# A change to a kernel

A Trainium2 kernel in raw Bass. Each change is traced through the code before it is run; then its result is given, and at the end why.

## The inputs

From the reference program:

~~~python
D_MODEL = 1024
BATCH = 1
SEQ = 1024
DEPTH = 2
CHUNK = 64
N_META = 16
N_A_LAYERS = DEPTH // 2
N_B_LAYERS = DEPTH - N_A_LAYERS
GDN_HEADS = 8
GDN_HEAD_DIM = 128
GDN_WIDTH = GDN_HEADS * GDN_HEAD_DIM
CONV_WIDTH = 4
SB_HEADS = 16
SB_HEAD_DIM = 64
SB_WIDTH = SB_HEADS * SB_HEAD_DIM
SB_BLOCK = 128
D_FF = -(-(8 * D_MODEL) // (3 * 256)) * 256
GDN_IN_COLS = 4 * GDN_WIDTH + 2 * GDN_HEADS
EPS = 1e-6
kernel_name = "yoco_gdn_stickbreaking_hybrid"
_drawn_inputs = setup_inputs
def setup_inputs(seed: int = 0) -> dict:
    key = jax.random.key(seed)
    ks = jax.random.split(key, 20)
    f32 = jnp.float32
    dense = lambda k, shape, fan_in: jax.random.normal(k, shape, f32) * (fan_in ** -0.5)
    gain = lambda k, shape: 1.0 + 0.02 * jax.random.normal(k, shape, f32)
    dt = jnp.exp(jax.random.uniform(ks[5], (N_A_LAYERS, GDN_HEADS), f32, math.log(1e-3), math.log(1e-1)))
    return {
        "x": jax.random.normal(ks[0], (BATCH, SEQ, D_MODEL), f32),
        "meta_tokens": jax.random.normal(ks[1], (N_META, D_MODEL), f32),
        "gdn_norm_g": gain(ks[2], (N_A_LAYERS, D_MODEL)),
        "gdn_w_in": dense(ks[3], (N_A_LAYERS, D_MODEL, GDN_IN_COLS), D_MODEL),
        "gdn_conv_w": dense(ks[4], (N_A_LAYERS, CONV_WIDTH, 3 * GDN_WIDTH), CONV_WIDTH),
        "gdn_a_log": jnp.log(jax.random.uniform(ks[6], (N_A_LAYERS, GDN_HEADS), f32, 1.0, 16.0)),
        "gdn_dt_bias": dt + jnp.log(-jnp.expm1(-dt)),
        "gdn_onorm_g": gain(ks[7], (N_A_LAYERS, GDN_HEAD_DIM)),
        "gdn_w_out": dense(ks[8], (N_A_LAYERS, GDN_WIDTH, D_MODEL), GDN_WIDTH),
        "kv_norm_g": gain(ks[9], (D_MODEL,)),
        "w_kv": dense(ks[10], (D_MODEL, 2 * SB_WIDTH), D_MODEL),
        "sb_norm_g": gain(ks[11], (N_B_LAYERS, D_MODEL)),
        "sb_w_q": dense(ks[12], (N_B_LAYERS, D_MODEL, SB_WIDTH), D_MODEL),
        "sb_w_o": dense(ks[13], (N_B_LAYERS, SB_WIDTH, D_MODEL), SB_WIDTH),
        "ffn_norm_g": gain(ks[14], (DEPTH, D_MODEL)),
        "ffn_w_gate_up": dense(ks[15], (DEPTH, D_MODEL, 2 * D_FF), D_MODEL),
        "ffn_w_down": dense(ks[16], (DEPTH, D_FF, D_MODEL), D_FF),
        "final_norm_g": gain(ks[17], (D_MODEL,)),
    }
def setup_inputs(seed=0):
    import zlib
    import numpy as np
    out = dict(_drawn_inputs(seed))
    spreads = {}
    factors = {'gdn_onorm_g': 4.438,
     'kv_norm_g': 5.395,
     'sb_norm_g': 8.0,
     'ffn_norm_g': 3.021,
     'final_norm_g': 2.872}
    for name, (base, spread) in spreads.items():
        noise = np.random.default_rng([zlib.crc32(name.encode()), seed]).standard_normal(out[name].shape)
        drawn = base * np.exp(spread * noise) if base else spread * noise
        out[name] = __import__('jax').numpy.asarray(drawn.astype(out[name].dtype))
    for name, factor in factors.items():
        out[name] = (out[name] * factor).astype(out[name].dtype)
    return out
~~~

## The kernel

This version passes the check below. Parts that the changes do not touch are left out, as marked.

~~~python
import concourse.bass as bass
from concourse import mybir
from contextlib import ExitStack
F32 = mybir.dt.float32
F32R = mybir.dt.float32r
BF16 = mybir.dt.bfloat16
ALU = mybir.AluOpType
ACT = mybir.ActivationFunctionType
D = 1024
KT = D // 128
SEQ = 1024
META = 16
L = SEQ + META
# ... lines 14 to 19 left out
GW = HG * C
LEVELS = 7
BELOW = [(2, 4, 26, 2), (4, 8, 13, 4), (8, 16, 6, 8), (16, 32, 3, 16), (32, 40, 2, 32)]
WIDTH = [52, 52, 48, 48, 64]
TXW = 2 * C + 256
NEG = -1e30
LOG_EXP = "natural_log_exp_and_others"
QB = SEQ // 128
PAIRS = 8
ALL_CH = [(0, 348), (348, 346), (694, 346)]
# ... lines 30 to 35 stand in the diff
        self.job0 = prev.job0 + prev.jobs if prev else 0
        self.mm0 = prev.mm0 + prev.mm if prev else 0
        self.mm = (jobs if mm_jobs is None else mm_jobs) * self.nch
        self.slot0 = [prev.slot0[s] + prev.used(s) for s in range(6)] if prev else [0] * 6
    def used(self, s):
        return len(range(s, self.jobs, self.ring)) if s < self.ring else 0
P_IN = Phase(32, 4, ALL_CH, None)
P_GO = Phase(8, 4, ALL_CH, P_IN)
P_F0 = Phase(6 * FG, 6, ALL_CH, P_GO, 4 * FG)
P_KV = Phase(16, 4, ALL_CH, P_F0)
P_Q = Phase(8, 4, SEQ_CH, P_KV)
P_O = Phase(8, 4, SEQ_CH, P_Q)
P_F1 = Phase(6 * FG, 6, SEQ_CH, P_O, 4 * FG)
# ... lines 49 to 51 left out
def level_blocks(b):
    full = C // (2 * b)
    rest = C - full * 2 * b
    return ([(0, full, 2 * b)] if full else []) + ([(full * 2 * b, 1, rest)] if rest else [])
# ... lines 56 to 71 left out
            n += 1
        if u in V_SLOT and j < PAIRS - 1:
            no["V", j + 1, V_SLOT[u]] = n
            n += 1
    return no
TURN_NO = turn_numbers()
def last_turn(U):
    return TURN_NO["P", U, len(TURNS[UNITS[U % NU][1]]) - 1]
def z_place(U):
    u = U % NU
# ... lines 82 to 88 stand in the diff
    ds = bass.ds
    s_in = nc.dram_tensor("s_in", (NC, 128, 32 * C), F32).ap()
    s_kh = nc.dram_tensor("s_kh", (8, 128, L), F32).ap()
    s_kl = nc.dram_tensor("s_kl", (8, 128, L), F32).ap()
    s_dv = nc.dram_tensor("s_dv", (8, 128, L), F32).ap()
    s_g = nc.dram_tensor("s_g", (NC, 8, C), F32).ap()
    s_qh = nc.dram_tensor("s_qh", (8, 128, SEQ), F32).ap()
    s_ql = nc.dram_tensor("s_ql", (8, 128, SEQ), F32).ap()
    s_in_w = s_in.rearrange("c p (t j) -> t p c j", t=32)
    w_in = gdn_w_in[0].rearrange("(k p) n -> p k n", p=128)
# ... lines 99 to 105 left out
    with ctx:
# ... lines 107 to 110 left out
        hT = keep("hT", [128, KT, L])
# ... lines 112 to 118 left out
        with ExitStack() as a:
# ... lines 120 to 140 left out
            WL45 = [over_x(f"WL{s}", [128, D], F32R) for s in (4, 5)]
            WH45 = [over_x(f"WH{s}", [128, D], F32R) for s in (4, 5)]
            gact = over_x("gact", [128, L])
            aact = over_x("aact", [128, L])
            AH = over_x("AH", [128, 2, L], F32R)
            AL = over_x("AL", [128, 2, L], F32R)
# ... lines 147 to 254 left out
        WL = [keep(f"WL{s}", [128, D], F32R) for s in range(4)] + WL45
        WH = [keep(f"WH{s}", [128, D], F32R) for s in range(4)] + WH45
        YH = keep("YH", [128, KT, L], F32R)
        YL = keep("YL", [128, KT, L], F32R)
        PS = ctx.enter_context(nc.psum_tensor("PS", [128, 8, 512], F32))
        raw_in = [sem(f"raw_in{s}") for s in range(6)]
        w_gain, w_hi, w_lo, mm_chunk, taken, d_mm, d_add = (sem(n) for n in (
            "w_gain", "w_hi", "w_lo", "mm_chunk", "taken", "d_mm", "d_add"))
        y_hi, y_lo, sq_r, acc_r, ss_r, ssln, r_r = (sem(n) for n in (
            "y_hi", "y_lo", "sq_r", "acc_r", "ss_r", "ssln", "r_r"))
# ... lines 265 to 274 left out
        gate_r, silu_g, gate_2, act_a, act_h, act_l = (sem(n) for n in (
            "gate_r", "silu_g", "gate_2", "act_a", "act_h", "act_l"))
        o_out = [sem(f"o_out{i}") for i in range(4)]
        block = ctx.enter_context(nc.Block())
        SQ0 = {P_GO: 0, P_F0: 24, P_O: 27}
        ACC0 = {P_GO: 0, P_F0: 21, P_O: 30}
        R0 = {P_GO: 0, P_F0: 3, P_O: 6}
        SQ_END, R_END = 43, 8
        Y0 = {"x": 0, P_GO: 9, P_F0: 19, P_O: 22}
# ... lines 284 to 291 left out
        def lower(t, v):
            first, step, count, width = BELOW[v]
            lead = max(0, first + width - step)
            return t[..., lead:lead + step * count].rearrange(("p (m w) -> p m w" if len(t.shape) == 2 else "p h (m w) -> p h m w"),
                                                              w=step)[..., first - lead:first - lead + width]
# ... lines 297 to 334 left out
        PLACE = {P_GO: {lc: i for i, lc in enumerate(GO_ORDER)},
# ... lines 336 to 341 left out
        def _(sp):
# ... lines 343 to 401 left out
            def plain(ph, first):
                for l in range(first, ph.jobs):
                    sp.wait_ge(mm_chunk, ph.mm0 + ph.nch * (l - 3))
                    weight(ph, l)
            def gate_up(ph, layer, s, col):
                sp.dma_start(slot3(raw[s]), w_gu[layer][:, :, ds(col, 128)]).then_inc(raw_in[s], 16)
            def down_rows(layer, s, row):
                sp.dma_start(raw[s][:, :], w_dn[layer][ds(row, 1)].rearrange("a p n -> p (a n)")).then_inc(raw_in[s], 16)
            def ffn(ph, layer, before):
                nch, DU = ph.nch, 8 * ph.nch
                d0 = 24 * FG * layer
                for s, col in ((0, 0), (1, FF), (2, 128), (3, FF + 128)):
                    sp.wait_ge(mm_chunk, before.mm0 + before.nch * (before.jobs - 3 + s))
                    gate_up(ph, layer, s, col)
                sp.wait_ge(mm_chunk, ph.mm0)
                gate_up(ph, layer, 4, 256)
                down_rows(layer, 5, 0)
                sp.wait_ge(mm_chunk, ph.mm0 + nch)
                down_rows(layer, 0, 1)
                def group(g, last):
                    for s, col in ((1, FF), (2, 128), (3, FF + 128), (4, 256)):
                        sp.wait_ge(mm_chunk, g * (4 * nch) + (ph.mm0 + nch * (s + 1) - 4 * nch))
                        if s == 4 and last:
                            down_rows(layer, 4, g * 2)
                        else:
                            gate_up(ph, layer, s, g * 256 + col)
                    sp.wait_ge(d_mm, g * DU + d0)
                    if last:
                        down_rows(layer, 5, g * 2 + 1)
                    else:
                        down_rows(layer, 5, g * 2)
                        down_rows(layer, 0, g * 2 + 1)
                with sp.Fori(1, FG - 1) as g:
                    group(g, False)
                group(FG - 1, True)
# ... lines 437 to 442 left out
            ffn(P_F0, 0, P_GO)
            sp.wait_ge(d_mm, 24 * (FG - 1))
# ... lines 445 to 452 left out
            def load_pair(j):
                KL, KH, QS = keys_of(j)
                for b in range(2):
                    head = slice(64 * b, 64 * b + 64)
                    for half in range(2):
                        rows = slice(64 * half, 64 * half + 64)
                        sp.dma_start(KL[b][rows, :].bitcast(F32), s_kl[j, head]).then_inc(t_load[b], 16)
                        sp.dma_start(QS[b][rows, :].bitcast(F32), (s_qh, s_ql)[half][j, head]).then_inc(t_load[b], 16)
# ... lines 461 to 487 left out
            for t in range(QB):
# ... lines 489 to 495 left out
        def _(pool):
# ... lines 497 to 537 left out
            for i in ON_POOL:
                t0, n, _ = TILES[i]
                pool.wait_ge(y_hi, i + 1)
                pool.tensor_tensor(YL[:, :, t0:t0 + n], hT[:, :, t0:t0 + n], YH[:, :, t0:t0 + n].bitcast(F32),
                                   ALU.subtract).then_inc(y_lp, 1)
            def squares(h, g):
                pool.wait_ge(c_load, 16 * (h + 1))
                if h:
                    pool.wait_ge(cs["ss"][g], h)
                src = Xqk[:, :, :].rearrange("p (w h) j -> p w h j", w=2)[:, :, HG * g:HG * g + HG, :]
                pool.tensor_tensor(sq[g][:, :, :].rearrange("p w (h j) -> p w h j", h=HG), src, src,
                                   ALU.mult).then_inc(cs["sq"][g], 1)
            for j, (h, s) in enumerate(IN_JOBS):
# ... lines 551 to 553 left out
                if j == 27:
                    squares(0, 0)
                    squares(0, 1)
# ... lines 557 to 603 left out
            for c in range(-1, NC + 1):
# ... lines 605 to 616 left out
                if head and h:
                    squares(h, 0)
# ... lines 619 to 625 left out
                if head and h:
                    squares(h, 1)
# ... lines 628 to 639 left out
            def accumulate(ph):
                for l in range(1, ph.jobs):
                    for ch, (t0, n) in enumerate(ph.chunks):
                        pool.wait_ge(sq_r, SQ0[ph] + ph.nch * l + ch + 1)
                        pool.tensor_tensor(sqa[:, t0:t0 + n], sqa[:, t0:t0 + n], sqt[:, 0:n], ALU.add).then_inc(acc_r, 1)
            def ffn(ph, layer):
                nch, chs = ph.nch, ph.chunks
                t00 = chs[0][0]
                a0 = 6 * FG * layer
                with pool.Fori(0, FG) as g:
                    for t in range(2):
                        for ch, (t0, n) in enumerate(chs):
                            o = slice(t0 - t00, t0 - t00 + n)
                            pool.wait_ge(silu_g, g * (2 * nch) + (a0 + nch * t + ch + 1))
# ... lines 654 to 663 stand in the diff
                if l // 8 != 1:
                    pool.dma_start((s_kh, None, s_qh)[l // 8][m], partH[b][:, 0:n].bitcast(F32)).then_inc(stored[b], 16)
                    pool.dma_start((s_kl, None, s_ql)[l // 8][m], partL[b][:, 0:n].bitcast(F32)).then_inc(stored[b], 16)
                else:
                    pool.dma_start(s_dv[m], partL[b][:, :].bitcast(F32)).then_inc(stored[b], 16)
            for l in range(23):
                store(l)
                if l == 19:
                    pool.memset(dV0[:, 0:8, 64:192], 0.0).then_inc(t_zero, 1)
                    pool.memset(dV0[:, 8, :], 0.0).then_inc(t_zero, 1)
# ... lines 674 to 684 left out
        def _(act):
            def hi(s, count):
                act.wait_ge(raw_in[s], count)
                act.activation(WH[s][:, :], raw[s][:, :], ACT.Copy).then_inc(w_hi, 1)
            def hi_scaled(s, count):
                act.wait_ge(w_gain, count)
                act.activation(WH[s][:, :], raw[s][:, :], ACT.Copy).then_inc(w_hi, 1)
# ... lines 692 to 704 left out
            for i, (t0, n, _) in enumerate(TILES):
                act.wait_ge(x_tr, 2 * i + (1 if i < 2 else 3))
                act.activation(hT[:, 0:4, t0:t0 + n], PS[:, 4 + 2 * (i % 2), :].rearrange("p (k n) -> p k n", k=4)[:, :, 0:n],
                               ACT.Copy).then_inc(x_cpa, 1)
                if i == 3:
                    hi_scaled(0, 1)
                act.wait_ge(x_cpa, i + 1)
                act.wait_ge(x_cpv, i + 1)
                act.activation(YH[:, :, t0:t0 + n], hT[:, :, t0:t0 + n], ACT.Copy).then_inc(y_hi, 1)
                if i == 5:
                    hi_scaled(1, 2)
            for i, (t0, n, t) in enumerate(TILES):
# ... lines 717 to 723 left out
            hi_scaled(2, 3)
# ... lines 725 to 730 left out
            hi_scaled(3, 4)
            def in_job(j):
# ... lines 733 to 740 left out
                if j + 4 < len(IN_JOBS):
                    hi_scaled(j % 4, j + 5)
# ... lines 743 to 803 left out
            def result(t, g):
                act.wait_ge(cs["op"][g], t + 1)
                if t:
                    act.wait_ge(cs["oss"][g], t)
                    act.wait_ge(cs["on"][g], 2 * t)
                act.activation(osq[g][:, :], PS[:, 4 + g + 2 * (t == NC - 1), 0:GW], ACT.Square).then_inc(cs["oc"][g], 1)
                act.activation(o[g][:, :], PS[:, 4 + g + 2 * (t == NC - 1), 0:GW], ACT.Copy).then_inc(cs["oc"][g], 1)
# ... lines 811 to 817 left out
            def high(ch, g):
                t0, n = ALL_CH[ch]
# ... lines 820 to 825 left out
            for c in range(-1, NC + 1):
# ... lines 827 to 848 left out
                if tail:
                    result(t, 1)
                if head:
                    masked(h, 1)
                if tail:
                    result(t, 0)
# ... lines 855 to 893 left out
            def residual(ph, nxt):
# ... lines 895 to 897 left out
                for l in range(ph.jobs):
                    for ch, (t0, n) in enumerate(ph.chunks):
# ... lines 900 to 903 left out
                        act.activation(dst, hT[:, l, t0:t0 + n], ACT.Square).then_inc(sq_r, 1)
# ... lines 905 to 907 left out
                for ch, (t0, n) in enumerate(ph.chunks):
                    rsqrt(rs[:, t0:t0 + n], PS[:, 2 * ph.nch + ch % 2, 0:n], R0[ph] + ch)
                hi(3, 16 * (nxt.slot0[3] + 1))
            def ffn(ph, layer):
                nch, chs = ph.nch, ph.chunks
                t00 = chs[0][0]
                W = chs[-1][0] + chs[-1][1] - t00
                DU = 8 * nch
                d0 = 24 * FG * layer
                a0 = 6 * FG * layer
                def silu(g, t):
                    for ch, (t0, n) in enumerate(chs):
                        o = slice(t0 - t00, t0 - t00 + n)
                        act.wait_ge(gate_r, g * (2 * nch) + (a0 + nch * t + ch + 1))
                        act.activation(gact[:, o], gact[:, o], ACT.Silu).then_inc(silu_g, 1)
                def high(g, t):
                    act.wait_ge(act_a, g * (2 * nch) + (a0 + nch * (t + 1)))
                    act.wait_ge(d_mm, g * DU + d0)
                    act.activation(AH[:, t, 0:W], aact[:, 0:W], ACT.Copy).then_inc(act_h, 1)
# ... lines 927 to 941 left out
                with act.Fori(0, FG - 1) as g:
                    body(g, True)
                body(FG - 1, False)
                return high
            residual(P_GO, P_F0)
            last_high = ffn(P_F0, 0)
            hi_scaled(0, 33)
            hi_scaled(1, 34)
            last_high(FG - 1, 1)
            act.preload_act_table_set(LOG_EXP)
            for ch, (t0, n) in enumerate(ALL_CH):
                act.wait_ge(d_add, 24 * (FG - 1) + 8 * (ch + 1))
                act.activation(YH[:, :, t0:t0 + n], hT[:, :, t0:t0 + n], ACT.Copy).then_inc(y_hi, 1)
                if ch == 2:
                    act.wait_ge(ss_r, R0[P_F0] + 1)
# ... lines 957 to 963 stand in the diff
                b, n = l % 2, L if l < 16 else SEQ
                if l // 8 == 1:
                    return
                done = TAKEN0[P_KV] + 3 * (l + 1) if l < 16 else TAKEN0[P_Q] + 2 * (l - 15)
                act.wait_ge(taken, done)
                if l > 1:
                    act.wait_ge(stored[b], stored_by(l - 2))
                act.activation(partH[b][:, 0:n], obuf[:, b, 0:n], ACT.Copy).then_inc(t_hi, 1)
            for l in range(23):
                high_part(l)
                if l < 20:
                    hi_scaled(l % 4, 32 + l + 5)
# ... lines 976 to 1033 left out
            def result(ch):
                act.wait_ge(t_ot, 4 * PAIRS - 2 * ch)
                act.activation(XH[:, PAIRS - 1, META + 512 * ch:META + 512 * ch + 512], oT[:, 512 * ch:512 * ch + 512],
                               ACT.Copy).then_inc(t_oh, 1)
            result(1)
            result(0)
            residual(P_O, P_F1)
            last_high = ffn(P_F1, 1)
            last_high(FG - 1, 1)
            act.preload_act_table_set(LOG_EXP)
            for t in range(QB):
# ... lines 1045 to 1054 left out
        def _(dve):
            def lo(s, count):
                dve.wait_ge(w_hi, count)
                dve.tensor_tensor(WL[s][:, :], raw[s][:, :], WH[s][:, :].bitcast(F32), ALU.subtract).then_inc(w_lo, 1)
# ... lines 1059 to 1062 left out
            def low(i):
                t0, n, _ = TILES[i]
                dve.wait_ge(y_hi, i + 1)
                dve.tensor_tensor(YL[:, :, t0:t0 + n], hT[:, :, t0:t0 + n], YH[:, :, t0:t0 + n].bitcast(F32),
                                  ALU.subtract).then_inc(y_lo, 1)
            for i, (t0, n, _) in enumerate(TILES):
                dve.wait_ge(x_tr, 2 * i + (2 if i < 2 else 4))
                dve.tensor_copy(hT[:, 4:8, t0:t0 + n],
# ... lines 1071 to 1088 left out
            dve.sem_inc(y_lo, len(ON_POOL))
            dve.tensor_tensor(pick[:, :], ident[:, 0:16], ident[:, 32:48], ALU.add).then_inc(p_cp, 1)
            dve.wait_ge(p_cp, 3)
            dve.tensor_tensor(pick[:, :], pick[:, :], ident[:, 64:80], ALU.add).then_inc(p_cp, 1)
# ... lines 1093 to 1096 left out
            dve.tensor_tensor(pick[:, :], pick[:, :], ident[:, 96:112], ALU.add).then_inc(p_cp, 1)
# ... lines 1098 to 1108 left out
            def decay_rows(ch):
                t0, n = ALL_CH[ch]
                dve.wait_ge(ab_mm, ch + 1)
                dve.tensor_tensor(abT[:, t0:t0 + n], PS[:, 6 + ch % 2, 0:n], rsA[:, t0:t0 + n], ALU.mult).then_inc(ab_cp, 1)
            def in_job(j):
# ... lines 1114 to 1121 left out
                for ch, (t0, n) in enumerate(ALL_CH):
# ... lines 1123 to 1125 left out
                if s < 3:
# ... lines 1127 to 1130 left out
                    for i in range(4):
# ... lines 1132 to 1134 left out
                        else:
                            dve.wait_ge(conv, 4 * j + i)
                            y = dve.scalar_tensor_tensor(cac[:, :], cin[:, i:i + L], w, cac[:, :], ALU.mult, ALU.add)
# ... lines 1138 to 1164 left out
            dve.tensor_tensor(t80[0][:, :, :], a3, dtb[:, :].unsqueeze(1).broadcast_to([C, NC, 8]), ALU.add).then_inc(sml, 1)
# ... lines 1166 to 1171 left out
            dve.tensor_tensor(t80[0][:, :, :], t80[0][:, :, :], t80[1][:, :, :], ALU.add).then_inc(sml, 1)
            dve.tensor_scalar(t80[2][:, :, :], t80[2][:, :, :], 1.0, None, ALU.add).then_inc(sml, 1)
# ... lines 1174 to 1187 left out
            def differences(h, g):
# ... lines 1189 to 1192 left out
                for i in range(HG):
                    dve.scalar_tensor_tensor(dec[g][:, i * C:(i + 1) * C], gBc[0:C, HG * g + i, :],
                                             sm[:, h, HG * g + i:HG * g + i + 1], negm[:, :], ALU.subtract, ALU.add)
                dve.tensor_tensor(kdx[g][:, :].unsqueeze(2), gBc[0:C, HG * g:HG * g + HG, C - 1:C],
                                  sm[:, h, HG * g:HG * g + HG].unsqueeze(2), ALU.subtract).then_inc(cs["dm"][g], 1)
# ... lines 1198 to 1220 left out
            def first_m(h, g):
                dve.wait_ge(cs["ft"][g], h + 1)
                ps3 = by_head(PS[0:C, 2 * g + 1, 0:GW])
                dve.tensor_tensor(split(by_head(MB[g][:, :])[:, :, 0:52], 0), lower(ps3, 0),
                                  lower(ident[0:C, 0:C], 0).unsqueeze(1).broadcast_to([C, HG, 26, 2]), ALU.add).then_inc(cs["mh"][g], 1)
                dve.tensor_tensor(by_head(M[g][:, :]), ps3,
                                  ident[0:C, 0:C].unsqueeze(1).broadcast_to([C, HG, C]), ALU.add).then_inc(cs["u"][g], 1)
            def add_u(c, v, g):
                dve.wait_ge(cs["xu"][g], 6 * c + v + 1)
                if v < 5:
                    dst = upper(by_head(M[g][:, :]), v)
                    y = split(by_head(PS[0:C, 2 * g + 1, 0:4 * WIDTH[v]]), v)
                    if v < 3:
# ... lines 1234 to 1236 left out
                        dve.tensor_tensor(new, y[:, :, 1:2 * n:2, :], old, ALU.add).then_inc(cs["mh"][g], 1)
                        dve.wait_ge(cs["mh"][g], 4 * c + v + 2)
                    dve.tensor_tensor(dst, y, dst, ALU.add).then_inc(cs["u"][g], 1)
                else:
                    dst = by_head(U[c % 2][g][0:64, :])[:, :, 64:C]
                    dve.tensor_tensor(dst, by_head(PS[0:64, 2 * g, 0:160]), dst, ALU.add).then_inc(cs["uf"][g], 1)
            def residue(t, g):
# ... lines 1244 to 1247 left out
                dve.tensor_tensor(Ru[g][:, :], V[t % 2][g][:, :], PS[0:C, 4 + g + 2 * (t == NC - 1), :], ALU.subtract).then_inc(cs["r"][g], 1)
# ... lines 1249 to 1253 left out
            def state(t, g):
                dve.wait_ge(cs["sp"][g], t + 1)
                dve.wait_ge(cs["sm2"][g], t + 1)
                dve.tensor_tensor(S[g][:, :], PS[:, 6 + g, :], S[g][:, :], ALU.add).then_inc(cs["snew"][g], 1)
# ... lines 1258 to 1265 left out
            def low(ch, g):
                t0, n = ALL_CH[ch]
                dve.wait_ge(x_hi, 2 * ch + g + 1)
                dve.tensor_tensor(XL[:, HG * g:HG * g + HG, t0:t0 + n], onx[:, HG * g:HG * g + HG, t0:t0 + n],
                                  XH[:, HG * g:HG * g + HG, t0:t0 + n].bitcast(F32), ALU.subtract).then_inc(x_lo, 1)
            for c in range(-1, NC + 1):
# ... lines 1272 to 1276 left out
                if c == NC:
                    lo(2, P_GO.job0 + 3)
                    lo(3, P_GO.job0 + 4)
# ... lines 1280 to 1329 left out
                if c == NC - 1:
                    lo(0, P_GO.job0 + 1)
                    lo(1, P_GO.job0 + 2)
# ... lines 1333 to 1339 left out
            def residual(ph, col, yc):
                if ph is P_O:
                    for s in (2, 3):
                        lo(s, ph.job0 + s + 1)
                t00, t01 = ph.chunks[0][0], ph.chunks[-1][0] + ph.chunks[-1][1]
                def add(l, ch):
                    t0, n = ph.chunks[ch]
                    dve.wait_ge(mm_chunk, ph.mm0 + PLACE[ph][l, ch] + 1)
                    dst = hT[:, l, t0:t0 + n]
                    dve.tensor_tensor(dst, PS[:, ph.nch * (l % 2) + ch, 0:n], dst, ALU.add).then_inc(taken, 1)
                if ph is P_GO:
                    for l, ch in GO_ORDER[0:6]:
                        add(l, ch)
                for l in range(ph.jobs):
                    g = pvec[:, col + l:col + l + 1]
                    for ch, (t0, n) in enumerate(ph.chunks):
                        dst = hT[:, l, t0:t0 + n]
                        if l > 1 or ph is P_O:
                            add(l, ch)
                        if l == ph.jobs - 1:
                            dve.wait_ge(taken, TAKEN0[ph] + ph.nch * l + ch + 1)
                            dve.tensor_scalar(YH[:, l, t0:t0 + n], dst, g, None, ALU.mult).then_inc(y_hi, 1)
                            dve.wait_ge(y_hi, yc + l + ch + 1)
                            dve.scalar_tensor_tensor(YL[:, l, t0:t0 + n], dst, g, YH[:, l, t0:t0 + n].bitcast(F32),
                                                     ALU.mult, ALU.subtract).then_inc(y_lo, 1)
                    if l < ph.jobs - 1:
                        dve.wait_ge(taken, TAKEN0[ph] + max(PLACE[ph][l, ch] for ch in range(ph.nch)) + 1)
                        dve.tensor_scalar(YH[:, l, t00:t01], hT[:, l, t00:t01], g, None, ALU.mult).then_inc(y_hi, 1)
                        dve.wait_ge(y_hi, yc + l + 1)
                        dve.scalar_tensor_tensor(YL[:, l, t00:t01], hT[:, l, t00:t01], g, YH[:, l, t00:t01].bitcast(F32),
                                                 ALU.mult, ALU.subtract).then_inc(y_lo, 1)
                    if l:
                        lo((l - 1) % 4, ph.job0 + l + 4)
                lo(3, ph.job0 + ph.jobs + 4)
            def ffn(ph, layer):
                nch, chs = ph.nch, ph.chunks
                t00 = chs[0][0]
                W = chs[-1][0] + chs[-1][1] - t00
                DU = 8 * nch
                d0 = 24 * FG * layer
                a0 = 6 * FG * layer
                banks = down_banks(nch)
                def gate(g, t):
                    dve.wait_ge(act_a, g * (2 * nch) + (a0 + nch * t))
                    for ch, (t0, n) in enumerate(chs):
                        o = slice(t0 - t00, t0 - t00 + n)
                        dve.wait_ge(mm_chunk, g * (4 * nch) + (ph.mm0 + 2 * nch * t + ch + 1))
                        dve.tensor_tensor(gact[:, o], PS[:, ch, 0:n], rs[:, t0:t0 + n], ALU.mult).then_inc(gate_r, 1)
                def up(g, t):
                    dve.wait_ge(act_h, g * 2 + (t + 2 * FG * layer))
                    dve.wait_ge(act_l, g * 2 + (t + 2 * FG * layer))
                    for ch, (t0, n) in enumerate(chs):
                        o = slice(t0 - t00, t0 - t00 + n)
                        dve.wait_ge(gate_2, g * (2 * nch) + (a0 + nch * t + ch + 1))
                        dve.wait_ge(mm_chunk, g * (4 * nch) + (ph.mm0 + nch * (2 * t + 1) + ch + 1))
                        dve.tensor_tensor(aact[:, o], PS[:, nch + ch, 0:n], gact[:, o], ALU.mult).then_inc(act_a, 1)
                    dve.wait_ge(act_h, g * 2 + (t + 1 + 2 * FG * layer))
                    dve.wait_ge(act_a, g * (2 * nch) + (a0 + nch * (t + 1)))
                    dve.tensor_tensor(AL[:, t, 0:W], aact[:, 0:W], AH[:, t, 0:W].bitcast(F32), ALU.subtract).then_inc(act_l, 1)
                def add(g, u, banks=banks):
                    ch, m = u // 8, u % 8
                    t0, n = chs[ch]
                    dve.wait_ge(d_mm, g * DU + (d0 + u + 1))
                    if u == 0:
                        dve.wait_ge(d_add, g * DU + d0)
                    dst = hT[:, m, t0:t0 + n]
                    dve.tensor_tensor(dst, PS[:, banks[u % len(banks)], 0:n], dst, ALU.add).then_inc(d_add, 1)
                def body(g):
                    j = ph.job0 + 1
# ... lines 1409 to 1417 left out
                    for u in range(DU):
                        add(g, u)
                    lo(4, g * 6 + (j + 10))
                for ch in range(nch):
                    dve.wait_ge(r_r, R0[P_O if layer else P_GO] + ch + 1)
                gate(0, 0)
                lo(4, ph.job0 + 5)
                with dve.Fori(0, FG - 1) as g:
                    body(g)
                g = FG - 1
                up(g, 0)
                lo(5, ph.job0 + 6 * g + 6)
                if not layer:
                    gain(0, KVN, 16 * (P_KV.slot0[0] + 1))
                gate(g, 1)
                if not layer:
                    lo(0, P_KV.job0 + 1)
                    gain(1, KVN, 16 * (P_KV.slot0[1] + 1))
                up(g, 1)
# ... lines 1437 to 1455 stand in the diff
                for i, w in enumerate((4, 2, 1)):
                    dve.wait_ge(acc_r, a + i)
                    dve.tensor_tensor(sqb[:, b, 0:w, 0:n], sqb[:, b, 0:w, 0:n], sqb[:, b, w:2 * w, 0:n], ALU.add).then_inc(acc_r, 1)
            def scan(U):
                n = z_place(U)[1]
                dve.wait_ge(t_kp, U + 1)
                P = P_of(U)[:, 0:n][:, ::-1]
                dve.tensor_tensor_scan(P, P, P, 1.0, ALU.mult, ALU.bypass).then_inc(t_p, 1)
            def low_part(l):
                m, b, n = l % 8, l % 2, L if l < 16 else SEQ
                x = obuf[:, b, 0:n]
                if l > 1:
                    dve.wait_ge(stored[b], stored_by(l - 2))
                if l // 8 == 1:
                    dve.wait_ge(taken, TAKEN0[P_KV] + 3 * (l + 1))
                    d = partL[b][:, :].bitcast(F32)
                    dve.tensor_tensor(d[:, 1:L], x[:, 0:L - 1], x[:, 1:L], ALU.subtract)
                    dve.tensor_scalar(d[:, 0:1], x[:, 0:1], -1.0, None, ALU.mult)
                    dve.tensor_copy(bias[:, m, 0, :], x[:, 0:SEQ].rearrange("p (i q) -> p i q", q=128)[:, :, 127])
                    dve.tensor_copy(bias[:, m, 1, :], x[:, META:L].rearrange("p (i q) -> p i q", q=128)[:, :, 127]).then_inc(t_lo, 1)
                else:
# ... lines 1477 to 1485 stand in the diff
                    if l == P_KV.jobs + P_Q.jobs - 1:
                        scan(0)
                        scan(1)
                    if l > 1:
                        dve.wait_ge(t_lo, l - 1)
                    else:
                        dve.wait_ge(stored[b], 16 * 16)
                    for ch, (t0, n) in enumerate(ph.chunks):
                        o0 = t0 - ph.chunks[0][0]
                        if l == 0:
                            dve.wait_ge(r_r, R0[P_F0] + ch + 1)
                        dve.wait_ge(mm_chunk, ph.mm0 + ph.nch * m + ch + 1)
                        bank = ph.nch * b + ch if ph is P_KV else q_bank(m, ch)
                        dve.tensor_tensor(obuf[:, b, o0:o0 + n], PS[:, bank, 0:n], rs[:, t0:t0 + n],
# ... lines 1500 to 1502 left out
                    if l + 3 < P_KV.jobs + P_Q.jobs:
                        lo((l + 3) % 4, P_KV.job0 + l + 4)
# ... lines 1505 to 1507 left out
            residual(P_GO, FN, Y0[P_GO])
            ffn(P_F0, 0)
            project()
            def outputs(j, ch):
# ... lines 1512 to 1516 left out
                for w, (q0, q1) in enumerate(((0, 96), (96, 128))):
                    v = bias[:, j, w, 4 * ch:4 * ch + 4].unsqueeze(2).broadcast_to([128, 4, q1 - q0])
                    dve.tensor_tensor(dst[:, :, q0:q1], src[:, :, q0:q1], v, ALU.add).then_inc(t_ot, 1)
            def pair_result(j):
                dve.wait_ge(t_oh, j + 1)
                dve.tensor_tensor(XL[:, j, META:L], oT[:, :], XH[:, j, META:L].bitcast(F32), ALU.subtract).then_inc(t_ol, 1)
            for unit in range(2, PAIRS * NU):
# ... lines 1524 to 1528 left out
                    pair_result(j - 1)
                if j and u in (1, 2):
                    outputs(j - 1, 2 - u)
                if j == PAIRS - 1 and u in (8, 10):
                    lo(u // 2 - 4, P_O.job0 + u // 2 - 3)
            for ch in (1, 0):
                outputs(PAIRS - 1, ch)
                dve.wait_ge(t_oh, PAIRS + 1 - ch)
                cols = slice(META + 512 * ch, META + 512 * ch + 512)
                dve.tensor_tensor(XL[:, PAIRS - 1, cols], oT[:, 512 * ch:512 * ch + 512], XH[:, PAIRS - 1, cols].bitcast(F32),
# ... lines 1539 to 1545 stand in the diff
            def chunk(s, bank, t0, n, hi=YH, low=YL, late=None):
                for k in range(KT):
                    if late and k == KT - 1:
                        pe.wait_ge(*late)
                    wh, wl = WH[s][:, 128 * k:128 * k + 128], WL[s][:, 128 * k:128 * k + 128]
                    xh, xl = hi[:, k, t0:t0 + n], low[:, k, t0:t0 + n]
                    pe.matmul(PS[:, bank, 0:n], wl, xh, start=(k == 0), stop=False)
                    pe.matmul(PS[:, bank, 0:n], wh, xl, start=False, stop=False)
                    m = pe.matmul(PS[:, bank, 0:n], wh, xh, start=False, stop=(k == KT - 1))
                m.then_inc(mm_chunk, 1)
            def turn_in(i):
# ... lines 1557 to 1562 left out
                for half in range(2):
                    for k in range(4):
                        f = 4 * half + k
                        m = pe.transpose(PS[:, 4 + 2 * (i % 2) + half, 128 * k:128 * k + n], xin[0:n, t, 128 * f:128 * f + 128],
                                         ident[0:n, 0:n])
                    m.then_inc(x_tr, 1)
            def first_chunk(j, ch):
                t0, n = ALL_CH[ch]
                pe.wait_ge(w_lo, j + 1)
                pe.wait_ge(y_lo, Y_NEED[ch][0])
# ... lines 1573 to 1586 left out
            def decay_products(ch):
                t0, n = ALL_CH[ch]
# ... lines 1589 to 1592 left out
                for k in range(2):
                    for q in range(4):
                        f = 2 * q + k
                        m = pe.matmul(PS[32 * q:32 * q + 32, 6 + ch % 2, 0:n], wab[:, f, :], hT[:, f, t0:t0 + n], start=(k == 0),
# ... lines 1597 to 1619 left out
            def in_job(j):
                pe.wait_ge(w_lo, j + 1)
                for ch, (t0, n) in enumerate(ALL_CH):
# ... lines 1623 to 1786 left out
            def go_chunk(l, ch):
                t0, n = ALL_CH[ch]
                pe.wait_ge(w_lo, P_GO.job0 + l + 1)
# ... lines 1790 to 1877 left out
            def residual(ph, nxt):
# ... lines 1879 to 1884 left out
                else:
                    for l in range(ph.jobs):
                        pe.wait_ge(w_lo, ph.job0 + l + 1)
                        for ch, (t0, n) in enumerate(ph.chunks):
# ... lines 1889 to 1893 left out
                pe.wait_ge(w_lo, nxt.job0 + 1)
                for ch, (t0, n) in enumerate(nxt.chunks):
                    pe.wait_ge(y_lo, Y0[ph] + 8 + ch)
# ... lines 1897 to 1901 left out
            def total(ph, ch):
                t0, n = ph.chunks[ch]
                pe.wait_ge(acc_r, ACC0[ph] + ph.nch * (ph.jobs - 2) + ch + 1)
                if ch >= 2:
                    pe.wait_ge(ssln, R0[ph] + ch - 1)
                pe.matmul(PS[:, 2 * ph.nch + ch % 2, 0:n], ones[:, :], sqa[:, t0:t0 + n], start=True, stop=True).then_inc(ss_r, 1)
            def ffn(ph, layer):
                nch, chs = ph.nch, ph.chunks
                DU = 8 * nch
                d0 = 24 * FG * layer
# ... lines 1912 to 1942 stand in the diff
                            pe.wait_ge(act_a, g * (2 * nch) + (s0 + nch))
# ... lines 1944 to 1956 stand in the diff
            def scores(U):
                j, u = divmod(U, NU)
                h, i = UNITS[u]
                KL, KH, QS = keys_of(j)
                z0, n = z_place(U)
                q = QS[h][:, 128 * i:128 * i + 128]
                if u in (0, 2):
                    pe.wait_ge(t_load[u // 2], 96 * (j + 1))
                if U > 1:
                    pe.wait_ge(t_kp, U - 1 if u else U)
# ... lines 1967 to 2005 left out
            def weigh(U):
# ... lines 2007 to 2009 left out
                bank, c0 = 6 + i // 4, 128 * (i % 4)
# ... lines 2011 to 2013 left out
                for k in range(i + 1):
                    for h in range(2):
                        pe.matmul(PS[64 * h:64 * h + 64, bank, c0:c0 + 128], V[:, k, 192 * h:192 * h + 64],
                                  P[h][:, 128 * k:128 * k + 128], start=(k == 0), stop=False, tile_position=(0, 64 * h))
                for h in range(2):
                    m = pe.matmul(PS[64 * h:64 * h + 64, bank, c0 + 96:c0 + 128], V[:, i + 1, 192 * h:192 * h + 64],
# ... lines 2020 to 2027 left out
                if parts > 1:
                    turn(U, 1)
                if U and (U - 1) % 4 > 1:
                    weigh(U - 1)
                if parts > 2:
                    turn(U, 2)
                if u in V_SLOT and j < PAIRS - 1:
                    turn_values(j + 1, V_SLOT[u])
            def project():
# ... lines 2037 to 2048 stand in the diff
                    if ph is P_Q and m == 1:
                        pe.wait_ge(taken, TAKEN0[P_Q])
                    if ph is P_Q and m == P_Q.jobs - 1:
                        scores(0)
                        turn_values(0, 0)
                        turn_values(0, 1)
                        scores(1)
                        turn_values(0, 2)
# ... lines 2057 to 2068 stand in the diff
                    pe.wait_ge(d_add, 24 * FG + 16 * (FG - 1) + 8)
                else:
                    pe.wait_ge(d_add, 24 * FG + 16 * FG)
                if t:
                    v = max(i for i in range(t) if OUT_BANK[i] == b) if b in OUT_BANK[:t] else None
                    if v is not None:
                        pe.wait_ge(x_cpv, 9 + v + 1)
                for k in range(KT):
                    m = pe.transpose(PS[:, b + k // 4, 128 * (k % 4):128 * (k % 4) + 128],
                                     hT[:, k, META + 128 * t:META + 128 * t + 128], ident[:, :])
                m.then_inc(x_tr, 1)
            residual(P_GO, P_F0)
            ffn(P_F0, 0)
# ... lines 2082 to 2089 left out
            for t in range(4, QB):
                final(t)
# ... lines 2092 to 2109 left out
~~~

## The check

Each version is built for the chip and then run in the instruction-level simulator with its race detector on. The run must end, and the outputs must be finite and agree with the reference within bounds. A version can fail by a data race, a semaphore race, a deadlock, NaN or inf, wrong values, a read of memory that it has not written, or a refusal by the build. The simulator fills memory that was never written with NaN and refuses most reads of bytes that still belong to an earlier tile. The race detector takes semaphore waits and drains, with what follows from them, as order. Queue order serves between TensorE's matmuls and transposes, except in the row-tile case below; on another engine it does not order a compute instruction's write after an earlier compute instruction's read, whatever the distance. It also counts as data races, when nothing orders them, two engines on one PSUM bank and 32-partition quadrant, reads included; two matmuls from different row tiles of one tiling mode into one bank and quadrant; and two Pool instructions in which different Q7 cores both read or both write the same 16 partitions, the cores being counted from each operand's start partition. A wait on an engine's compute instruction covers its earlier compute instructions. Most reads of SBUF or PSUM bytes last written under another tensor's name are refused, padding included.

## Change 1, to the kernel above

~~~diff
--- before.py
+++ after.py
@@ -30,6 +30,7 @@
 SEQ_CH = [(META, 512), (META + 512, 512)]
 SEQ_NCH = [(META + 256 * i, 256) for i in range(4)]
 FG = FF // 256
+FIN0 = 9
 class Phase:
     def __init__(self, jobs, ring, chunks, prev, mm_jobs=None):
         self.jobs, self.ring, self.chunks, self.nch = jobs, ring, chunks, len(chunks)
@@ -82,7 +83,9 @@
     n = META + 128 * (UNITS[u][1] + 1)
     return (0 if u % 2 == 0 else 2048 - max(n, 512)), n
 def down_banks(nch):
-    return list(range(2 * nch, 8)) + list(range(nch, 2 * nch))
+    return [6, 7, 4, 5, 3] if nch == 3 else [4, 5, 6, 7, 2, 3]
+def last_banks(nch):
+    return [0, 1, 2, 6, 7] if nch == 3 else [4, 5, 6, 7]
 def trunk(nc, x, meta_tokens, gdn_norm_g, gdn_w_in, gdn_conv_w, gdn_a_log, gdn_dt_bias, gdn_onorm_g,
           gdn_w_out, kv_norm_g, w_kv, sb_norm_g, sb_w_q, sb_w_o, ffn_norm_g, ffn_w_gate_up,
           ffn_w_down, final_norm_g, out):
@@ -654,10 +657,6 @@
                             pool.tensor_tensor(gact[:, o], gact[:, o], rs[:, t0:t0 + n], ALU.mult).then_inc(gate_2, 1)
             accumulate(P_GO)
             ffn(P_F0, 0)
-            for ch, (t0, n) in enumerate(ALL_CH):
-                pool.wait_ge(y_hi, Y0[P_F0] + ch + 1)
-                pool.tensor_tensor(YL[:, :, t0:t0 + n], hT[:, :, t0:t0 + n], YH[:, :, t0:t0 + n].bitcast(F32),
-                                   ALU.subtract).then_inc(y_lo, 1)
             def store(l):
                 m, b, n = l % 8, l % 2, L if l < 16 else SEQ
                 pool.wait_ge(t_lo, l + 1)
@@ -957,7 +956,7 @@
                 act.activation(sqb[:, ch % 2, :, 0:n], hT[:, :, t0:t0 + n], ACT.Square).then_inc(sq_r, 1)
                 if ch == 1:
                     hi_scaled(2, 35)
-                    hi_scaled(3, 36)
+            hi_scaled(3, 36)
             for ch, (t0, n) in enumerate(ALL_CH):
                 rsqrt(rs[:, t0:t0 + n], PS[:, 6 + ch % 2, 0:n], R0[P_F0] + ch)
             def high_part(l):
@@ -1437,19 +1436,24 @@
                 if not layer:
                     lo(1, P_KV.job0 + 2)
                 for u in range(DU):
-                    add(g, u, banks[:4] if layer else banks)
-                    if layer and u >= 11 and u % 2:
-                        result((u - 11) // 2)
-                    if not layer and u == 7:
+                    add(g, u, last_banks(nch))
+                    if layer and 0 <= u - FIN0 - 1 < 4:
+                        result(u - FIN0 - 1)
+                    if not layer and u == 1:
                         gain(2, KVN, 16 * (P_KV.slot0[2] + 1))
-                    if not layer and u == 15:
-                        squares(0)
+                    if not layer and u in (13, 21):
+                        rest(u // 8 - 1)
             def result(t):
                 z = PS[:, :, :].rearrange("p b n -> p (b n)")[:, 512 * OUT_BANK[t]:512 * OUT_BANK[t] + D]
                 if t == 0:
                     dve.wait_ge(c_dt, 48)
                 dve.wait_ge(r_r, R_END + t + 1)
                 dve.scalar_tensor_tensor(fo[:, t % 4, :], z, fsq[:, t:t + 1], gB[:, :], ALU.mult, ALU.mult).then_inc(x_cpv, 1)
+            def rest(ch):
+                t0, n = ALL_CH[ch]
+                dve.wait_ge(y_hi, Y0[P_F0] + ch + 1)
+                dve.tensor_tensor(YL[:, :, t0:t0 + n], hT[:, :, t0:t0 + n], YH[:, :, t0:t0 + n].bitcast(F32),
+                                  ALU.subtract).then_inc(y_lo, 1)
             def squares(ch):
                 n, b, a = ALL_CH[ch][1], ch % 2, ACC0[P_F0] + 3 * ch
                 dve.wait_ge(sq_r, SQ0[P_F0] + ch + 1)
@@ -1477,9 +1481,11 @@
                     dve.wait_ge(t_hi, l + 1 if l < 8 else l - 7)
                     dve.tensor_tensor(partL[b][:, 0:n], x, partH[b][:, 0:n].bitcast(F32), ALU.subtract).then_inc(t_lo, 1)
             def project():
+                squares(0)
+                rest(2)
                 lo(2, P_KV.job0 + 3)
+                squares(1)
                 gain(3, KVN, 16 * (P_KV.slot0[3] + 1))
-                squares(1)
                 squares(2)
                 for l in range(P_KV.jobs + P_Q.jobs):
                     ph, m, b = (P_KV, l, l % 2) if l < P_KV.jobs else (P_Q, l - P_KV.jobs, l % 2)
@@ -1539,7 +1545,7 @@
                                   ALU.subtract).then_inc(t_ol, 1)
             residual(P_O, FN + 8, Y0[P_O])
             ffn(P_F1, 1)
-            for t in range(3, QB):
+            for t in range(4, QB):
                 result(t)
         @block.tensor
         def _(pe):
@@ -1912,31 +1918,38 @@
                 s0 = 6 * FG * layer
                 banks = down_banks(nch)
                 t00 = chs[0][0]
-                def down(g, sa, sb, banks, finish=None):
+                def half(g, u, t, sl, bank):
+                    ch, m = u // 8, u % 8
+                    t0, n = chs[ch]
+                    wh, wl = WH[sl][:, 128 * m:128 * m + 128], WL[sl][:, 128 * m:128 * m + 128]
+                    ah, al = AH[:, t, t0 - t00:t0 - t00 + n], AL[:, t, t0 - t00:t0 - t00 + n]
+                    pe.matmul(PS[:, bank, 0:n], wl, ah, start=(t == 0), stop=False)
+                    pe.matmul(PS[:, bank, 0:n], wh, al, start=False, stop=False)
+                    return pe.matmul(PS[:, bank, 0:n], wh, ah, start=False, stop=(t == 1))
+                def down(g, sa, sb, banks, first, finish=None):
+                    for u in range(first):
+                        half(g, u, 0, sa, banks[u])
                     pe.wait_ge(act_l, g * 2 + (2 + 2 * FG * layer))
                     for u in range(DU):
-                        ch, m = u // 8, u % 8
-                        t0, n = chs[ch]
-                        bank = PS[:, banks[u % len(banks)], 0:n]
+                        bank = banks[u % len(banks)]
                         if u >= len(banks):
                             pe.wait_ge(d_add, g * DU + (d0 + u - len(banks) + 1))
-                        for t, s in ((0, sa), (1, sb)):
-                            wh, wl = WH[s][:, 128 * m:128 * m + 128], WL[s][:, 128 * m:128 * m + 128]
-                            ah, al = AH[:, t, t0 - t00:t0 - t00 + n], AL[:, t, t0 - t00:t0 - t00 + n]
-                            pe.matmul(bank, wl, ah, start=(t == 0), stop=False)
-                            pe.matmul(bank, wh, al, start=False, stop=False)
-                            y = pe.matmul(bank, wh, ah, start=False, stop=(t == 1))
-                        y.then_inc(d_mm, 1)
-                        if finish and u >= 9 and u % 2:
-                            finish((u - 9) // 2)
+                        if u >= first:
+                            half(g, u, 0, sa, bank)
+                        if u == 0 and first:
+                            pe.wait_ge(w_lo, 6 * g + ph.job0 + 6)
+                        half(g, u, 1, sb, bank).then_inc(d_mm, 1)
+                        if finish and FIN0 <= u:
+                            finish(u)
+                def between(u):
+                    if u - FIN0 < 4:
+                        final(u - FIN0)
                 def body(g, last):
                     j = ph.job0 + 1
                     for k, (s, bank0) in enumerate(((1, nch), (2, 0), (3, nch), (4, 0))):
                         if k == 3 and last:
                             break
                         pe.wait_ge(w_lo, g * 6 + (j + k + 1))
-                        if k == 0:
-                            pe.wait_ge(d_add, g * DU + d0)
                         if k == 1:
                             pe.wait_ge(gate_r, g * (2 * nch) + (s0 + nch))
                         if k == 2:
@@ -1944,13 +1957,20 @@
                         if k == 3:
                             pe.wait_ge(gate_r, g * (2 * nch) + (s0 + 2 * nch))
                         for ch, (t0, n) in enumerate(chs):
+                            if k == 0 and ch == 1:
+                                pe.wait_ge(d_add, g * DU + d0)
                             chunk(s, bank0 + ch, t0, n)
                     if last:
-                        pe.wait_ge(w_lo, g * 6 + (j + 5))
-                        down(g, 4, 5, banks[:4] if layer else banks, final if layer else None)
+                        pe.wait_ge(w_lo, g * 6 + (j + 4))
+                        pe.wait_ge(act_l, g * 2 + (1 + 2 * FG * layer))
+                        if not layer:
+                            pe.wait_ge(gate_r, 2 * nch * FG)
+                        tops = last_banks(nch)
+                        down(g, 4, 5, tops, len(tops), between if layer else None)
                     else:
                         pe.wait_ge(w_lo, g * 6 + (j + 6))
-                        down(g, 5, 0, banks)
+                        down(g, 5, 0, banks, 0)
+                        pe.wait_ge(d_add, g * DU + (d0 + DU - 4))
                 with pe.Fori(0, FG - 1) as g:
                     body(g, False)
                 body(FG - 1, True)
@@ -2037,12 +2057,9 @@
                 def total_kv(ch):
                     n = ALL_CH[ch][1]
                     pe.wait_ge(acc_r, ACC0[P_F0] + 3 * ch + 3)
-                    if ch == 0:
-                        pe.wait_ge(d_add, 24 * FG)
                     if ch == 2:
                         pe.wait_ge(ssln, R0[P_F0] + 1)
                     pe.matmul(PS[:, 6 + ch % 2, 0:n], ones[:, :], sqb[:, ch % 2, 0, 0:n], start=True, stop=True).then_inc(ss_r, 1)
-                total_kv(0)
                 for l in range(P_KV.jobs + P_Q.jobs):
                     ph, m = (P_KV, l) if l < P_KV.jobs else (P_Q, l - P_KV.jobs)
                     pe.wait_ge(w_lo, P_KV.job0 + l + 1)
@@ -2057,12 +2074,16 @@
                         pe.wait_ge(t_ca, 3)
                     for ch, (t0, n) in enumerate(ph.chunks):
                         if l == 0:
+                            pe.wait_ge(d_add, 24 * FG - 3 + ch)
                             pe.wait_ge(y_lo, Y0[P_F0] + ch + 1)
                         if m >= 2:
                             pe.wait_ge(taken, TAKEN0[ph] + ph.nch * (m - 2) + ch + 1)
                         chunk(l % 4, ph.nch * (m % 2) + ch if ph is P_KV else q_bank(m, ch), t0, n)
-                        if l == 0 and ch < 2:
-                            total_kv(ch + 1)
+                        if l == 0 and ch == 2:
+                            pe.wait_ge(d_add, 24 * FG)
+                            total_kv(0)
+                        if l == 1 and ch > 0:
+                            total_kv(ch)
             def final(t):
                 b = OUT_BANK[t]
                 if t < 4:
~~~

### Trace

1. Hunks in order.
   - `FIN0 = 9` is new.
   - `down_banks` becomes [6,7,4,5,3] for nch 3 and stays [4,5,6,7,2,3] for nch 2. `last_banks` is [0,1,2,6,7] or [4,5,6,7].
   - Pool loses the three YL subtractions that raised `y_lo`.
   - ACT moves `hi_scaled(3, 36)` behind the three-chunk loop.
   - DVE: the last group's adds use `last_banks`, results follow u=10..13, `gain(2)` moves to u=1, and `rest(0)`/`rest(1)` run at u=13/21. `project()` begins squares(0), rest(2), lo(2), squares(1), gain(3), squares(2). The trailing results start at 4.
   - PE: `down` is split into halves. The last group issues its t=0 halves early. The d_add wait at k=0 moves to ch 1, with a new wait at the body's end.
   - PE project: `total_kv` moves into l=0 and l=1, and d_add waits are added per chunk.

2. Non-last groups, layer 0 (DU=24). Next group's k=0, ch=0 writes bank 3 before the full d_add wait. The last down user of bank 3 is the last u with u%5=4, which is u=19. The body ends with `pe.wait_ge(d_add, g * DU + (d0 + DU - 4))`, so 20 adds (u=0..19) are done, exactly enough. Banks 4 and 5 are last used at u=22 and 23, and ch=1 waits for all 24.

3. Layer 1 (DU=16) has up banks 2 and 3. They are last used at u=10 and 11, and the end wait covers u=0..11. At g=0 the removed wait asked for d0, which is 0 in layer 0 and already reached in layer 1. It ordered nothing there.

4. Non-last down starts on 6, 7, 4, 5, 3 after act_l 2g+2. `up(g,1)` reads 3..5 before raising that act_l. Reuse at u>=5 waits for add u-5. DVE's default `banks` is the same list, so both sides agree.

5. Last group, weights. Is slot 4 ready at `g*6 + (j+4)`? With j=job0+1 this is job0+6g+5. DVE's `lo(4, g*6 + (j+10))` in the previous trip gives job0+6(g-1)+11, the same number. Slot 5 is job0+6g+6, raised by `lo(5, ...)` after up(g,0), and PE waits for it at u=0 before any t=1 half.

6. Last group, activations. The wait on act_l 2g+1 covers AL[:,0], and DVE waited act_h for AH[:,0] before writing it. ACT and DVE then write index 1 while PE reads index 0, so the bytes are disjoint. Index 1 is read only after act_l 2g+2.

7. Last group, banks. Layer 0 halves write 0, 1, 2 where `gate(g,1)` reads. `pe.wait_ge(gate_r, 2 * nch * FG)` asks for 6·FG, the full count after that gate. DVE reaches it after up(g,0), lo(5) and gain(0), none of which needs the halves. Banks 6 and 7 were drained by the previous group's adds, waited at k=0 ch=1. In layer 1, banks 4..7 are neither gate nor up banks, and the same wait covers them.

8. Do open accumulation groups disturb each other? The Trainium skill's PSUM page says the first matmul clears bits over its own bank and written quadrants only. Five groups sit in five banks. For u < first the t=0 half is not repeated. For u >= first, `start` is issued after the d_add wait for u-len+1. The sums are complete.

9. Last adds, layer 0. `rest(0)` at u=13 waits y_hi 20. ACT raises it after d_add 24(FG-1)+8, reached at u=7. `rest(1)` at u=21 needs 16 adds, reached at u=15. ACT's printed work before them is hi_scaled(0), hi_scaled(1), last_high and hi_scaled(2,35), served by gains at or before u=1. The SP wait that loads slot 2 is left out; the slot's last reader is the k=1 chunk, already past.

10. YL hazards for `rest`. Its old readers are P_F0 chunks. DVE waited mm_chunk through the last up chunk in `up(g,1)`, so overwriting is ordered. hT is ordered by y_hi, which follows ACT's d_add wait. y_lo goes 19 to 22, which equals Y0[P_O], and DVE is the only remaining incrementer. The removed Pool block's y_hi waits are not needed by `store`, whose t_lo wait comes from later DVE work.

11. Project banks. Last down banks by u%5: u=20→0, 21→1, 22→2, 23→6, 19→7. PE's l=0 chunk ch waits d_add 24FG-3+ch: adds up to u=20, 21, 22, matching banks 0, 1, 2. total_kv(0) on bank 6 waits 24FG. total_kv(1) on bank 7 is past u=19. Banks 3..5 for l=1 were read by up(g,1), behind act_l.

12. Is there a cycle through ss_r?
   - ACT at ch=2 writes YH and raises y_hi 22 before `act.wait_ge(ss_r, R0[P_F0] + 1)`.
   - DVE runs squares(0) from sq_r 25 and acc_r 21, then rest(2) raises y_lo 22.
   - PE finishes l=0 ch=2, then total_kv(0) gives ss_r 4.
   - ACT squares ch=2 into sqb[0], whose reader is done.
   - DVE's lo(2) needs hi_scaled(2,35) at ch=1, before ACT's wait; squares(1) needs sq_r 26. No cycle.

13. `hi_scaled(3,36)` now follows ACT's ch=2 square. It needs gain(3), which DVE issues before squares(2). squares(2) needs only sq_r 27, which precedes hi_scaled(3). rsqrt(0) then raises ssln 4. PE's l=1 waits only w_lo job0+2 (lo(1)), so total_kv(1) gets acc_r 27 and total_kv(2) acc_r 30 plus ssln 4. DVE's l=0 takes need r_r for ch 1 and 2, and PE waits for no `taken` until m=2. lo(3) comes after l=0, with its hi already done; PE needs it at l=3. This closes without a hang.

14. Layer 1 finals. PE calls final(0..3) after u=9..12, each past its add count of 8. DVE runs result(0..3) after u=10..13. OUT_BANK is left out; if final(2) shares with result(0), it waits for DVE after add 10, whose matmul PE has issued. If final(3) shares with result(1), that follows add 11, also issued. The matmul at u=13 needs add 9 only. result(3) needs d_mm of u=13, issued after final(3). The remaining loop starts at 4, so each result runs once. Finals 0..3 must avoid banks 4..7, as they already did with `banks[:4]`.

15. Weighing. The riskiest new access is the early t=0 halves into gate banks 0..2, closed by the gate_r wait of 6·FG. Next are bank 3 in the following group, closed by the DU-4 wait, and the reordered totals, whose waits form no cycle. No printed line shows a fault. Left over are the unseen SP load waits and OUT_BANK. The forecast is a pass.

Verdict before the run: it passes the check (chance of passing: 87 in 100).

### Result

The version passed the check. It also gave the right result on a Trainium2 chip.

## Why change 1 passed

A near version failed with a data race:

~~~text
PsumBankConflict: PSUM bank conflict (core 0): PE WRITE(PS) and the earlier DVE READ(PS) both use PSUM bank 4, partitions 0-31, and nothing orders them: the earlier instruction is DVE instruction #1397 and engine PE is only synchronized with DVE instructions through #1388.
Prior Instruction I-7007 : DVE TensorTensor wait:S[mm_chunk]>=251 out=[dt.float32@aact_set+348:[[1040, 128], [1, 346]]] in=[dt.float32@PS_set+2048:[[4096, 128], [1, 346]], dt.float32@gact_set+348:[[1040, 128], [1, 346]]] op=AluOpType.mult  update:S[act_a]++1
[cut]
~~~

From that version to this one:

~~~diff
--- before.py
+++ after.py
@@ -85,4 +85,6 @@
 def down_banks(nch):
     return [6, 7, 4, 5, 3] if nch == 3 else [4, 5, 6, 7, 2, 3]
+def last_banks(nch):
+    return [0, 1, 2, 6, 7] if nch == 3 else [4, 5, 6, 7]
 def trunk(nc, x, meta_tokens, gdn_norm_g, gdn_w_in, gdn_conv_w, gdn_a_log, gdn_dt_bias, gdn_onorm_g,
           gdn_w_out, kv_norm_g, w_kv, sb_norm_g, sb_w_q, sb_w_o, ffn_norm_g, ffn_w_gate_up,
@@ -1435,5 +1437,5 @@
                     lo(1, P_KV.job0 + 2)
                 for u in range(DU):
-                    add(g, u, banks[:4] if layer else banks)
+                    add(g, u, last_banks(nch))
                     if layer and 0 <= u - FIN0 - 1 < 4:
                         result(u - FIN0 - 1)
@@ -1962,7 +1964,8 @@
                         pe.wait_ge(w_lo, g * 6 + (j + 4))
                         pe.wait_ge(act_l, g * 2 + (1 + 2 * FG * layer))
-                        if layer == 0:
-                            pe.wait_ge(act_a, 2 * nch * g + nch)
-                        down(g, 4, 5, banks[:4] if layer else banks, 4, between if layer else None)
+                        if not layer:
+                            pe.wait_ge(gate_r, 2 * nch * FG)
+                        tops = last_banks(nch)
+                        down(g, 4, 5, tops, len(tops), between if layer else None)
                     else:
                         pe.wait_ge(w_lo, g * 6 + (j + 6))
@@ -2072,4 +2075,5 @@
                     for ch, (t0, n) in enumerate(ph.chunks):
                         if l == 0:
+                            pe.wait_ge(d_add, 24 * FG - 3 + ch)
                             pe.wait_ge(y_lo, Y0[P_F0] + ch + 1)
                         if m >= 2:
~~~

The easiest place to break is the early t=0 halves of the last down projection. They are issued after `act_l` shows only the first `up` done, while DVE still has PSUM reads left in that group.

In layer 0, `last_banks` gives [0, 1, 2, 6, 7]. Banks 0 to 2 are last read by `gate(g,1)`. `pe.wait_ge(gate_r, 2 * nch * FG)` waits for 6·11 = 66, the full layer-0 count. Banks 6 and 7 were freed by the previous group's adds.

In layer 0 the near version used `banks`, [6, 7, 4, 5, 3], with four early halves, which went to banks 6, 7, 4, 5, and it waited for `act_a` only to `2 * nch * g + nch`. That covers `up(g,0)` alone. The DVE read in the message sits at PS+2048, which is bank 4. Its `mm_chunk` wait of 251 equals 12·10 + 120 + 9 + 1 + 1, so it is chunk 1 of `up(10,1)`. The PE write is likely the early half with u=2.

The rule is in the message and in the Trainium skill's PSUM page: two engines on one bank and quadrant need an order. Because banks 0 to 2 now end the down projection, `pe.wait_ge(d_add, 24 * FG - 3 + ch)` guards the KV chunks.

The trace in hindsight. The forecast was right. Step 7 decided it: it names the `gate_r` wait of 6·FG and ties banks 0 to 2 to the reads of `gate(g,1)`, which that wait counts. Step 11 closes the matching reuse with correct counts (21, 22 and 23 adds of the last group).

Step 9 has one slip: "ACT's printed work before them is hi_scaled(0), hi_scaled(1), last_high and hi_scaled(2,35)". `hi_scaled(2, 35)` follows the `y_hi` increment to 21, so neither `rest(0)` nor `rest(1)` waits for it; only y_hi 22 comes after it. The conclusion stands.

Steps 9 and 14 leave the SP load wait and OUT_BANK open as unprinted; the pass settles both for the simulator, and the chip run gave the right result.

To carry over. When matmuls of a later product are issued early, list for each PSUM bank they start in the last read by another engine, and check that the wait before them counts that very read, not the preceding one of the same kind. When the bank list of a phase's last group changes, recheck the first writer of each bank in the next phase.
